# A change to a kernel

A Trainium2 kernel in raw Bass. Each change is traced through the code before it is run; then its result is given, and at the end why.

## The inputs

From the reference program:

~~~python
D_MODEL = 1024
BATCH = 1
SEQ = 256
DEPTH = 2
GRID_W = 64
CTX_LEN = 256
D_FF = 2816
CONV_WIDTH = 31
CONV_PAD = (CONV_WIDTH - 1) // 2
N_Q_HEADS = 16
N_KV_HEADS = 4
HEAD_DIM = 64
WINDOW = 128
BLOCK = 128
ROPE_BASE = 10000.0
NORM_EPS = 1e-6
N_MOD = 9
N_CONV_LAYERS = (DEPTH + 1) // 2
N_ATTN_LAYERS = DEPTH // 2
Q_DIM = N_Q_HEADS * HEAD_DIM
KV_DIM = N_KV_HEADS * HEAD_DIM
N_HEADS = D_MODEL // HEAD_DIM
MOBA_HEADS = N_HEADS // 2
DIL_HEADS = N_HEADS - MOBA_HEADS
MOBA_BLOCK = 256
MOBA_TOPK = 3
MOBA_QCHUNK = 16
DIL_PAIRS = ((128, 1), (512, 4), (2048, 16))
DIL_BLOCK = 128
NSA_HEADS = N_HEADS
NSA_GROUPS = 4
NSA_HPG = NSA_HEADS // NSA_GROUPS
NSA_CMP_LEN = 32
NSA_CMP_STRIDE = 16
NSA_CMP_HIDDEN = 2 * HEAD_DIM
NSA_SEL_BLOCK = 64
NSA_SEL_TOPN = 16
NSA_WINDOW = 512
NSA_WIN_BLOCK = 128
NSA_QCHUNK = 32
NSA_FORCE = 1.0e6
REL_BUCKETS = 32
REL_MAX_DIST = 2048
FFN_HIDDEN = -((-8 * D_MODEL) // (3 * 256)) * 256
PLE_DIM = 256
N_EVEN = (DEPTH + 1) // 2
def setup_inputs(seed=0):
    out = dict(first_inputs(seed))
    for name, value in second_inputs(seed + 1).items():
        if name != "x":
            out[name + "_2"] = value
    return out
def setup_inputs(seed=0):
    import zlib
    import numpy as np
    out = dict(_drawn_inputs(seed))
    spreads = {}
    factors = {'conv_pw1_b': 8.0,
     'conv_dw_b': 5.316,
     'conv_ln_b': 7.179,
     'conv_pw2_b': 4.038,
     'attn_sink': 8.0,
     'norm_mix_2': 8.0,
     'norm_ffn_2': 5.176,
     'norm_ple_2': 200.0,
     'qn_moba_2': 8.0,
     'kn_moba_2': 8.0,
     'qn_dil_2': 8.0,
     'kn_dil_2': 8.0,
     'qn_nsa_2': 8.0,
     'kn_cmp_2': 100.314,
     'kn_slc_2': 8.0,
     'kn_win_2': 8.0,
     'cmp_k_pos_2': 8.0,
     'cmp_k_b1_2': 64.0,
     'cmp_k_b2_2': 187.564,
     'cmp_v_pos_2': 24.371,
     'cmp_v_b1_2': 200.0,
     'cmp_v_b2_2': 64.0}
    for name, (base, spread) in spreads.items():
        noise = np.random.default_rng([zlib.crc32(name.encode()), seed]).standard_normal(out[name].shape)
        drawn = base * np.exp(spread * noise) if base else spread * noise
        out[name] = jnp.asarray(drawn.astype(out[name].dtype))
    for name, factor in factors.items():
        out[name] = (out[name] * factor).astype(out[name].dtype)
    return out
~~~

## The kernel

This version passes the check below. Parts that the changes do not touch are left out, as marked.

~~~python
from contextlib import ExitStack
import numpy as np
import concourse.bass as bass
from concourse import mybir
F32 = mybir.dt.float32
F32R = mybir.dt.float32r
ALU = mybir.AluOpType
ACT = mybir.ActivationFunctionType
AX = mybir.AxisListType
P = 128
D = 1024
DT = D // P
S = 256
# ... lines 14 to 17 left out
SLAB = SLAB_K * SLAB_N
FIRST, SECOND = slice(0, SLAB // 2), slice(SLAB // 2, SLAB)
# ... lines 20 to 94 left out
class Stage:
    def __init__(self, kind, slabs=0, T=S, mod=None, layer=0, ada=0, gate=None, how=None, gain=None, what=None):
        self.kind, self.slabs, self.T, self.mod, self.layer = kind, slabs, T, mod, layer
        self.ada, self.gate, self.how, self.gain, self.what = ada, gate, how, gain, what
        self.late, self.feeds, self.norm, self.both, self.direct = False, None, None, False, False
# ... lines 100 to 106 left out
def place_operands(plan):
    home = 0
    for st in plan:
        if st.kind == "norm":
            home = 0 if st.T == 2 * S and plan[plan.index(st) + 1].kind != "qkv" else 48
        st.home = home
        st.g_home = 80 if st.T == 2 * S else 0
def make_plan():
    st = [Stage("start"), Stage("ada", ada=10)]
    both = 2 * S
    for layer in range(2):
        st += [Stage("mods", mod=0, layer=layer, gate=None if layer else False),
               Stage("norm", T=both, how="mod", mod=0)]
# ... lines 120 to 122 left out
        st += [Stage("mods", mod=1, layer=layer),
               Stage("norm", T=both, how="mod", mod=1)]
        if layer == 1:
            st.insert(-1, Stage("mods", mod=2, layer=1))
        if layer == 0:
            st += [Stage("pw1", 8, T=both), Stage("conv"), Stage("pw2", 4, T=both, mod=1),
                   Stage("mods", mod=2, layer=0, gate=False),
                   Stage("norm", T=both, how="mod", mod=2),
                   Stage("up", 22, T=both, ada=22), Stage("mods", mod=2, layer=0, gate=True),
                   Stage("down", 12, T=both, mod=2)]
        else:
            st += [Stage("qkv", 6), Stage("att", what="window"), Stage("wo", 4, T=S, mod=1),
                   Stage("norm", T=S, how="mod", mod=2)]
            st += ffn_stages(1, S, mod=2)
    st[-1].both = True
    for layer in range(2):
        st += [Stage("norm", T=S, how="gain", gain=VCOL["norm_mix"] + DT * layer)]
        st[-1].both = layer == 0
        if layer == 0:
            st += [Stage("qknorm", 8, gain=VCOL["qk_gain_ab"]), Stage("att", 4, what="ab")]
        else:
            st += [Stage("nsa", len(NSA_ROWS), gain=VCOL["qk_gain_nsa"]), Stage("att", what="nsa")]
        st += [Stage("wo", 4, T=S, mod=None),
               Stage("norm", T=S, how="gain", gain=VCOL["norm_ffn"] + DT * layer)]
        st += ffn_stages(layer, S)
        st.insert(-1, Stage("pleload", layer=layer))
        st += [Stage("pleproj", 1, layer=layer), Stage("norm", T=S, how="gain", gain=VCOL["norm_ple"] + DT * layer),
               Stage("plegate", 4, layer=layer)]
    st += [Stage("end")]
    for i, norm in enumerate(st):
        if norm.kind == "norm" and norm.how == "gain" and st[i + 1].kind in ("up", "plegate"):
            before = [s for s in st[:i] if s.kind in ("down", "wo")][-1]
            norm.late, st[i + 1].late, before.feeds = True, True, norm
            st[i + 1].norm = norm
    for i, norm in enumerate(st):
        if norm.kind == "norm" and st[i - 1].kind == "plegate":
            st[i - 1].next_norm, norm.carried = norm, True
        if norm.kind == "norm" and not norm.late:
# ... lines 161 to 163 left out
            if st[j].kind in ("down", "pw2", "wo"):
                st[j].direct = norm.direct = True
# ... lines 166 to 168 left out
def plan_with_counts():
    at = dict(up=0, rs=0, inv=0, direct=0, add=0, n=0, m=0, u=0, h=0, sq=0, sum=0, std=0, g=0, q=0, att=0, qk=0, gp=0, ple=0)
    plan = make_plan()
    made, before = 0, None
    for st in plan:
        st.made = made
        st.add0, st.up0, st.rs0 = at["add"], at["up"], at["rs"]
        st.n0, st.m0, st.g0, st.q0, st.qk0, st.att0 = at["n"], at["m"], at["g"], at["q"], at["qk"], at["att"]
        st.gp0, st.ple0, st.inv0, st.direct0 = at["gp"], at["ple"], at["inv"], at["direct"]
        st.u0, st.h0, st.sq0, st.sum0, st.std0 = at["u"], at["h"], at["sq"], at["sum"], at["std"]
        at["n"] += st.slabs
        groups = dict(up=22, pw1=8, down=4, pw2=4, wo=4, plegate=4, pleproj=2, conv=2)
        at["m"] += st.slabs if st.kind in ("qkv", "qknorm", "nsa", "att") else groups.get(st.kind, 0)
# ... lines 182 to 187 left out
        elif st.kind == "norm":
            st.items = 2 * DT if (st.how == "mod" and st.T == 2 * S) else DT
            st.shared = st.how == "gain" and not st.late
            if not st.late:
                at["u"] += st.items // 2 if st.shared else st.items
            at["up"] += st.items // 2 if st.shared else 0
            at["rs"] += 0 if st.how == "mod" else 1
            at["inv"] += 0 if st.late else 1
            at["h"] += st.items if st.how != "final" else 0
            made = st.items
# ... lines 198 to 206 left out
        elif st.kind in ("qknorm", "nsa"):
            heads = len(NSA_HEADS) if st.kind == "nsa" else st.slabs
# ... lines 209 to 211 left out
        if st.kind in ("down", "pw2", "wo", "ada"):
            at["sq"] += 4
            at["add"] += 3 if st.direct else 4
            at["direct"] += 1 if st.direct else 0
        if st.kind in ("norm", "conv"):
            st.summed = st.kind == "norm" and before in ("down", "pw2", "wo", "ada")
# ... lines 218 to 221 left out
        if st.kind not in ("mods", "pleload", "pleproj"):
# ... lines 223 to 253 left out
def build(nc, slabs_d, x_d, vec_d, const_d, w2_d, tab_d, hot_d, rope_d, mask_d, p_d, out_d, stop_after=None):
    plan, NS = plan_with_counts()
    if stop_after is not None:
        end = plan[stop_after]
        end.kind = "end"
        plan = plan[:stop_after] + [end]
        NS = plan[-2].n0 + plan[-2].slabs + 2
# ... lines 261 to 263 left out
    with ExitStack() as ctx:
# ... lines 265 to 270 left out
        raw = sb("raw", [P, 2, SLAB])
        whi = sb("whi", [P, 2, SLAB], F32R)
        wlo = sb("wlo", [P, 2, SLAB], F32R)
# ... lines 274 to 359 left out
        hi_half = sem("hi_half")
        hi_ready = sem("hi_ready")
        lo_half = sem("lo_half")
        lo_ready = sem("lo_ready")
# ... lines 364 to 463 left out
        def raw_of(n, cols):
            return raw[:, n % 2, cols]
        def place(st, k):
            return (k // 2, k % 2) if st.items == 2 * DT else (k, 0)
# ... lines 468 to 471 left out
        def turn_bank(st, u):
            if st.what == "ab":
# ... lines 474 to 506 left out
        def _(sp):
# ... lines 508 to 516 left out
            def slab_behind_slab(n, row, i=0):
                sp.wait_ge(lo_ready, n - 1 + 2 * i)
# ... lines 519 to 522 left out
            def ada_behind_slab(a, row, n, i=0):
                sp.wait_ge(lo_ready, n + 1 + 2 * i)
# ... lines 525 to 527 left out
                    slab_behind_slab(first, first + ahead + 2 * i, i)
                    slab_behind_slab(first + 1, first + 1 + ahead + 2 * i, i)
                if (last - first) % 2:
                    slab_behind_slab(last - 1, last - 1 + ahead)
            at = 0
            for st in plan:
                if st.kind != "up" or not st.ada:
                    continue
                n, a, turns = st.n0, st.q0, st.ada // 2
                row = n + a
                if n:
                    slabs_behind(at, n, a)
                    slab_behind_slab(n, row + 1)
                    slab_behind_slab(n + 1, row + 3)
                else:
                    slab_behind_ada(0, row + 1, 0)
                    slab_behind_ada(1, row + 3, 1)
                    for j in range(2):
                        sp.dma_start(ada_raw[:, EXTRA - 2 + j, :], slabs_d[row + 2 * j])\
                            .then_inc(ada_landed[EXTRA - 2 + j], 16)
                    slab_behind_slab(2, row + 5)
                    slab_behind_slab(3, row + 7)
                    n, a, row, turns = n + 2, a + 2, row + 4, turns - 1
                ada_behind_slab(a, row, n)
                with sp.Fori(0, turns - 1) as i:
                    slab_behind_ada(n + 2, row + 5 + 4 * i, a, i)
                    ada_behind_slab(a + 1, row + 2 + 4 * i, n + 1, i)
                    slab_behind_ada(n + 3, row + 7 + 4 * i, a + 1, i)
                    ada_behind_slab(a + 2, row + 4 + 4 * i, n + 2, i)
                at, b, row = n + 2 * turns, a + 2 * turns, row + 4 * turns
                slab_behind_ada(at, row, b - 2)
                ada_behind_slab(b - 1, row - 2, at - 1)
                slab_behind_ada(at + 1, row + 1, b - 1)
                at += 2
            nsa = [st for st in plan if st.kind == "nsa"][0]
            slabs_behind(at, nsa.n0, b)
            for p, row in enumerate(NSA_ROWS):
                slab_behind_slab(nsa.n0 + p, nsa.n0 + row + b)
            slabs_behind(nsa.n0 + nsa.slabs, NS, b + 2)
            x_final(sp, plan[-1])
            sp.dma_start(out_d, x[:, :, 0:S]).then_inc(stored, 16)
            sp.wait_ge(stored, 16)
        @block.gpsimd
        def _(pool):
            nc.gpsimd.memset(eps[:, :], EPS).then_inc(eps_ready, 1)
            nc.gpsimd.memset(tab[:, :], 1.0).then_inc(eps_ready, 1)
            nc.gpsimd.memset(cwin[:, :, :], 0.0).then_inc(eps_ready, 1)
            nc.gpsimd.memset(eps_sq[:, :], EPS * EPS).then_inc(eps_ready, 1)
            pool.sem_inc(acc_free[0], 1)
            pool.sem_inc(acc_free[1], 1)
            pool.sem_inc(qk_done, 2)
            pool.sem_inc(s_free, 4)
            pool.sem_inc(pv_done, 2)
            pool.sem_inc(o_lo, 2)
            pool.sem_inc(pt_ready, 2)
            pool.sem_inc(t_ready, 6)
            pool.sem_inc(g_lo, 1)
            pool.sem_inc(g_prod, 1)
            pool.sem_inc(sq_added, 1)
            pool.wait_ge(eps_ready, 4)
            pool.dma_start(tab[0:32, :], tab_d).then_inc(loaded, 16)
            pool.dma_start(hot[:, :], hot_d).then_inc(loaded, 16)
            pool.wait_ge(lines_ready, 2)
            pool.dma_start(lines_d, lines[:, :]).then_inc(lines_done, 16)
            pool.wait_ge(lines_done, 16)
# ... lines 593 to 598 stand in the diff
                for k in range(1, st.items, 2):
                    if k >= 4:
                        pool.wait_ge(h_ready, st.h0 + k - 3)
                    nc.gpsimd.tensor_tensor(ub[:, k % 4, :], x[:, k, 0:S], rs[:, 0:S], ALU.mult).then_inc(u_pool, 1)
            go, skewed = 0, False
# ... lines 604 to 609 stand in the diff
                    pool.dma_start(skew_d, bass.AP(lines_d.tensor, 0, [[0, P], [1, NH * 768]])).then_inc(skew_done, 16)
                if st.kind == "qkv":
                    go += 1
                    pool.wait_ge(pool_go, go)
                    pool.dma_start(rope[:, :, :], rope_d.rearrange("p (a t) -> p a t", a=4)).then_inc(rope_landed, 16)
                    pool.dma_start(mask[:, :, :], mask_d.rearrange("p (a t) -> p a t", a=2)).then_inc(rope_landed, 16)
                if st.kind in ("qknorm", "nsa"):
                    go += 1
                    pool.wait_ge(pool_go, go)
                    ab = st.kind == "qknorm"
                    if not ab:
                        for kv in range(2):
                            pool.dma_start(mlp[:, kv, :], slabs_d[st.n0 + st.q0 + MLP_ROW + kv])\
                                .then_inc(mlp_landed[kv], 16)
# ... lines 624 to 629 stand in the diff
                        nc.gpsimd.memset(sc[:, :, :], 0.0).then_inc(vm_zero, 1)
                if st.kind == "nsa":
                    pool.wait_ge(vm_zero, 3)
                    pool.wait_ge(cmp_dve, 3)
                    for hl in range(4):
                        pool.dma_start(Vm[32 * hl:32 * hl + NCMP, hl:NH:4, :], vcmp[0:NCMP, :, :])\
                            .then_inc(vm_landed, 16)
                if st.kind == "pleload":
                    if st.layer:
                        pool.wait_ge(p_split, 2 * st.layer)
                    pool.dma_start(ptok[:, :, :], p_d[st.layer]).then_inc(p_landed, 16)
        @block.scalar
        def _(act):
            step = Steps(act, act_step)
            act.dma_start(vec[:, :], vec_d).then_inc(vec_landed, 16)
            act.dma_start(const[:, :], const_d).then_inc(const_landed, 16)
            act.dma_start(w2[:, :], w2_d).then_inc(const_landed, 16)
            def hi(n, i=0, per=0, halves=(0, 1)):
                if n >= NS:
                    return
                act.wait_ge(slab_landed[n % 2], landed(n) + i * (8 * per))
                for half in halves:
                    cols, used, ready = ((FIRST, half_used, hi_half), (SECOND, slab_used, hi_ready))[half]
                    if n >= 2:
                        act.wait_ge(used, n - 1 + i * per)
                    nc.scalar.activation(whi[:, n % 2, cols], raw_of(n, cols), ACT.Copy).then_inc(ready, 1)
            spares = iter(range(32))
            def preload(func):
                at = next(spares)
                nc.scalar.activation(spare[:, at:at + 1], eps[:, :], func)
            def start(st):
                act.wait_ge(vec_landed, 16)
                act.wait_ge(eps_ready, 4)
                nc.scalar.activation(cwin[:, :, 2], vec[:, VCOL["c"]:VCOL["c"] + DT], ACT.Silu).then_inc(c_ready, 1)
                nc.scalar.activation(cwin[:, :, 3], vec[:, VCOL["c_ctx"]:VCOL["c_ctx"] + DT], ACT.Silu)\
                    .then_inc(c_ready, 1)
            def ada_rows(st, p, i=0):
                swap = st.kind == "ada"
                act.wait_ge(ada_used, 2 * p + 2 + 2 * i)
                if p >= 2:
                    act.wait_ge(row_turned, p - (1 if swap else 0) + i)
                nc.scalar.activation(arow[:, p % 2 if swap else 0, :], ada_bank(st, p)[:, 0:SLAB_N], ACT.Copy)\
                    .then_inc(row_ready, 1)
            def squares(st, first, last):
                for c in range(first, last):
                    if c >= 2:
                        act.wait_ge(sum_done, st.sum0 + c - 1)
                    nc.scalar.activation(sq[:, c % 2, 0:st.T], x[:, c, 0:st.T], ACT.Square).then_inc(sq_ready, 1)
            def root(st):
                act.wait_ge(sum_done, st.sum0 + (1 if st.summed else DT))
                if st.late:
                    nc.scalar.activation(rs[:, 0:st.T], sums[:, 0:st.T], ACT.Sqrt, bias=eps[:, 0:1],
                                         scale=1.0 / D).then_inc(std_ready, 1)
                    return
                if st.both:
                    nc.scalar.activation(rs_tok[:, 2:4], tok_sums[:, 2:4, 0], ACT.Sqrt, bias=eps[:, 0:1],
                                         scale=1.0 / (D * ROOT_EPS * ROOT_EPS))
                n = st.T // P
                nc.scalar.activation(rs_tok[:, 0:n], tok_sums[:, 0:n, 0], ACT.Sqrt,
                                     bias=(eps_sq if st.both else eps)[:, 0:1], scale=1.0 / D).then_inc(std_ready, 1)
            def ada(st):
                for p in range(st.ada // 2):
                    if p == 4:
                        root(opening)
                        continue
# ... lines 695 to 738 left out
            def residual(st):
                ks = st.slabs // 4
# ... lines 741 to 756 left out
                def half(i):
                    for c in range(2):
                        for kk in range(ks):
                            if kk == ks - 1 and st.direct:
                                hi(st.n0 + 2 + ks * c + kk, i, 2 * ks, halves=(0,))
                            if kk == ks - 1 and st.direct and (i, c) == (1, 1):
# ... lines 763 to 781 left out
                            hi(st.n0 + 2 + ks * c + kk, i, 2 * ks,
                               halves=(1,) if kk == ks - 1 and st.direct else (0, 1))
# ... lines 784 to 787 left out
            def norm(st):
# ... lines 789 to 801 left out
                if st.direct:
                    hi(st.n0 + 1, halves=(1,))
                if st.shared:
# ... lines 805 to 807 left out
                for k in range(st.items):
                    if not st.shared:
# ... lines 810 to 814 left out
                    c, s = (k // 2, k % 2) if st.items == 2 * DT else (k, 0)
# ... lines 816 to 826 left out
                    if st is opening and k in (2, 3, 6, 8):
                        hi(int(k > 5), halves=((0,) if k in (2, 6) else (1,)))
# ... lines 829 to 919 left out
            def qknorm(st):
                n, m = st.n0, st.m0
                with act.Fori(0, st.slabs // 2) as i:
# ... lines 923 to 1027 left out
            def att(st):
# ... lines 1029 to 1057 left out
                ab = st.what == "ab"
                if ab:
# ... lines 1060 to 1062 left out
                if ab:
# ... lines 1064 to 1066 left out
                for u in range(0, UNITS, 2):
                    if ab and u % 8 == 0 and u:
# ... lines 1069 to 1076 left out
                    if ab and u % 8 in (2, 4):
                        hi(st.n0 + u // 8 + 2, halves=(u % 8 // 4,))
# ... lines 1079 to 1083 left out
                    if st.what == "nsa" and u in (4, 6):
                        hi(st.n0, halves=(u // 6,))
                    if not ab and u in (10, 12):
                        hi(st.n0 + 1, halves=(u // 12,))
# ... lines 1088 to 1116 left out
            run = dict(start=start, ada=ada, up=up, down=residual, pw2=residual, wo=residual, norm=norm, pw1=pw1,
# ... lines 1118 to 1123 left out
        def _(dve):
            step = Steps(dve, dve_step)
            def lo(n, i=0, per=0, halves=(0, 1)):
                if n >= NS:
                    return
                for half in halves:
                    cols, ready, low = ((FIRST, hi_half, lo_half), (SECOND, hi_ready, lo_ready))[half]
                    dve.wait_ge(ready, n + 1 + i * per)
                    nc.vector.tensor_tensor(wlo[:, n % 2, cols], raw_of(n, cols),
                                            whi[:, n % 2, cols].bitcast(F32), ALU.subtract).then_inc(low, 1)
# ... lines 1134 to 1149 left out
                dve.wait_ge(std_ready, st.std0 + 1)
                if st.late:
                    nc.vector.reciprocal(rs[:, 0:st.T], rs[:, 0:st.T]).then_inc(rs_ready, 1)
                else:
                    n = 4 if st.both else st.T // P
                    nc.vector.reciprocal(rs_tok[:, 0:n], rs_tok[:, 0:n]).then_inc(inv_ready, 1)
            def ada(st):
                for g in range(4):
                    dve.wait_ge(sq_ready, st.sq0 + g + 1)
                    dve.wait_ge(sq_added, st.add0 + g + 1)
                    nc.vector.tensor_tensor(prod[:, :, :], prod[:, :, :], sq[:, :, :], ALU.add).then_inc(sq_added, 1)
                inverse(opening)
                mods(plan[2], st.q0 + 8)
                nc.vector.memset(junk[:, :], 0.0).then_inc(mods_read, 1)
            def mods(st, rows=None):
                if st is plan[2] and rows is None:
                    return
                dve.wait_ge(row_turned, (rows or st.q0) // 2)
                gate = st.gate
                first = 24 * st.mod
                def sums_of(dst, tile):
                    M = Mod[:, 144 * st.layer + 2 * tile:144 * st.layer + 2 * tile + 2 * DT]
                    b = VCOL["ada_b"] + 72 * st.layer + tile
                    step.done(nc.vector.tensor_tensor(dst, M.rearrange("p (a b) -> p a b", b=2),
                                                      across(vec[:, b:b + DT], 2, 2), ALU.add))
                if gate is not True:
                    g = VCOL["norm_g"] + DT * (3 * st.layer + st.mod)
                    sums_of(mB[:, st.mod], first)
                    sums_of(mA[:, st.mod], first + DT)
                    step.done(nc.vector.scalar_tensor_tensor(mA[:, st.mod], mA[:, st.mod], 1.0,
                                                             across(vec[:, g:g + DT], 2, 2), ALU.add, ALU.mult))
                if gate is not False:
                    sums_of(mG[:, st.mod], first + 2 * DT)
                    if st.mod != 1:
                        step.done(nc.vector.tensor_scalar(mG[:, st.mod], mG[:, st.mod], 0.5, None, ALU.mult))
            def norm(st):
                if st.late:
                    inverse(st)
                    return
                x_final(dve, st)
                hhi, hlo = operand(st)
                if st is not opening:
                    inverse(st)
                if st.shared:
                    dve.wait_ge(rs_ready, st.rs0 + 1)
                else:
                    dve.wait_ge(rs_spread, st.inv0 + 1)
                def scaled(k):
                    scaled_row(nc.vector, st, k).then_inc(u_ready, 1)
                def low(k):
                    c, s = place(st, k)
                    cols = slice(S * s, S * s + S)
                    dve.wait_ge(h_hi, st.h0 + k + 1)
                    if st.how == "mod":
                        ins = nc.vector.scalar_tensor_tensor(hlo[:, c, cols], ub[:, k % 4, :],
                                                             mB[:, st.mod, c, s:s + 1],
                                                             hhi[:, c, cols].bitcast(F32), ALU.add, ALU.subtract)
                    elif k % 2:
                        ins = nc.vector.scalar_tensor_tensor(hlo[:, c, cols], ub[:, k % 4, :], gain_of(st, c),
                                                             hhi[:, c, cols].bitcast(F32), ALU.mult, ALU.subtract)
                    else:
                        ins = nc.vector.tensor_tensor(hlo[:, c, cols], ub[:, k % 4, :],
                                                      hhi[:, c, cols].bitcast(F32), ALU.subtract)
                    ins.then_inc(h_ready, 1)
                for k in (0, 2) if st.shared else (0, 1, 2):
# ... lines 1215 to 1221 stand in the diff
                    if k + 3 < st.items and (k % 2 or not st.shared):
                        if k:
                            dve.wait_ge(h_ready, st.h0 + k)
# ... lines 1225 to 1230 stand in the diff
                scale = across(rs[:, 0:S], 2)
                ghi, glo = gated_operand(st)
                dve.wait_ge(rs_ready, st.rs0)
                with dve.Fori(0, 11) as i:
                    lo(n + 2, i, 2, (0,))
                    dve.wait_ge(slab_used, n + 1 + 2 * i)
                    nc.vector.tensor_tensor(gate_sb[:, :, 0:S], a, scale, ALU.mult).then_inc(acc_free[m % 2], 1)
                    lo(n + 2, i, 2, (1,))
                    lo(n + 3, i, 2, (0,))
                    dve.wait_ge(slab_used, n + 2 + 2 * i)
                    nc.vector.tensor_tensor(prod[:, :, S:2 * S], b, scale, ALU.mult).then_inc(acc_free[(m + 1) % 2], 1)
                    dve.wait_ge(acc_free[(m + 1) % 2], freed(m + 1) + i)
                    dve.wait_ge(silu_done, st.gp0 + 1 + i)
                    dve.wait_ge(g_lo, st.g0 + 1 + i)
                    nc.vector.tensor_tensor(prod[:, :, 0:S], gate_sb[:, :, S:2 * S], prod[:, :, S:2 * S], ALU.mult)\
                        .then_inc(g_prod, 1)
                    lo(n + 3, i, 2, (1,))
                    dve.wait_ge(g_hi, st.g0 + 1 + i)
                    tiles = bass.ds(2 * i, 2)
                    nc.vector.tensor_tensor(glo[:, tiles, 0:S], prod[:, :, 0:S], ghi[:, tiles, 0:S].bitcast(F32),
                                            ALU.subtract).then_inc(g_lo, 1)
            def up(st):
                if st.late:
                    up_late(st)
                    return
                both = st.ada // 2
                ghi, glo = gated_operand(st)
                for first, count, ada in ((0, both, True), (both, 11 - both, False)):
                    if not count:
                        continue
                    n = st.n0 + 2 * first
                    m = st.m0 + 2 * first
                    T = st.T
                    with dve.Fori(0, count) as i:
                        lo(n + 2, i, 2)
                        lo(n + 3, i, 2, (0,))
                        dve.wait_ge(acc_free[m % 2], freed(m) + i)
                        dve.wait_ge(slab_used, n + 2 + i * 2)
                        dve.wait_ge(g_lo, st.g0 + first + 1 + i)
                        nc.vector.tensor_tensor(prod[:, :, 0:T], gate_sb[:, :, 0:T], acc[:, (m + 1) % 2, :, 0:T],
                                                ALU.mult).then_inc(acc_free[(m + 1) % 2], 1)
                        lo(n + 3, i, 2, (1,))
                        dve.wait_ge(g_hi, st.g0 + first + 1 + i)
                        tiles = bass.ds(2 * first + 2 * i, 2)
                        nc.vector.tensor_tensor(glo[:, tiles, 0:T], prod[:, :, 0:T],
                                                ghi[:, tiles, 0:T].bitcast(F32), ALU.subtract).then_inc(g_lo, 1)
            def residual(st):
                ks = st.slabs // 4
                hhi, hlo = operand(st.feeds or st)
                xf = x[:, :, :].rearrange("p a b -> p (a b)")
                mGf = mG[:, :, :, :].rearrange("p a b c -> p (a b c)")
                wide = 2 * S if st.both else st.T
                dve.wait_ge(g_lo, st.g0 + 1)
                step.done(nc.vector.memset(prod[:, :, 0:wide], 0.0))
                if st.kind == "pw2":
                    b2 = VCOL["pw2_b"]
                    step.done(nc.vector.tensor_tensor(gb[:, :, :], mG[:, 1], across(vec[:, b2:b2 + DT], 2, 2), ALU.mult))
                    for c in range(DT):
                        for s in range(2):
                            ins = nc.vector.tensor_scalar(x[:, c, S * s:S * s + S], x[:, c, S * s:S * s + S],
                                                          gb[:, c, s:s + 1], None, ALU.add)
                    step.done(ins)
                def half(i):
                    for c in range(2):
                        m = st.m0 + c
                        for kk in range(ks):
                            n = st.n0 + ks * c + kk
                            last = st.direct and (i, c, kk) == (1, 1, ks - 1)
                            if kk == ks - 1:
                                if st.direct:
                                    lo(n + 2, i, 2 * ks, halves=(0,))
# ... lines 1302 to 1319 left out
                                if st.feeds:
                                    for t in range(2):
# ... lines 1322 to 1324 left out
                                        nc.vector.scalar_tensor_tensor(
                                            hlo[:, tile, 0:S], x[:, tile, 0:S], vec[:, bass.ds(g + 4 * i, 1)],
                                            hhi[:, tile, 0:S].bitcast(F32), ALU.mult, ALU.subtract)\
# ... lines 1328 to 1332 left out
                            lo(n + 2, i, 2 * ks, halves=(1,) if kk == ks - 1 and st.direct else (0, 1))
# ... lines 1334 to 1349 left out
            def u_low(j):
                e = j - PE_TILES[0]
                dve.wait_ge(u_split, e + 1)
                nc.vector.tensor_tensor(ulo[:, 2 * e:2 * e + 2, :], ub2[:, 2 * j:2 * j + 2, :],
                                        uhi[:, 2 * e:2 * e + 2, :].bitcast(F32), ALU.subtract).then_inc(ulo_ready, 1)
            def pw1(st):
# ... lines 1356 to 1359 left out
                nc.vector.tensor_tensor(tap_lo[:, :], vec[:, w:w + CONV_W * len(PE_TILES)], tap_hi[:, :].bitcast(F32),
                                        ALU.subtract).then_inc(tap_split, 1)
                a, b = st.m0 % 2, (st.m0 + 1) % 2
                for i in range(4):
                    if i:
                        chain(23 * i - 23, 23 * i - 11)
                    lo(st.n0 + 2 + 2 * i)
                    if i:
                        chain(23 * i - 11, 23 * i)
                    if i == 3:
                        u_low(5)
                    dve.wait_ge(acc_free[a], freed(st.m0) + i)
                    dve.wait_ge(slab_used, st.n0 + 2 + 2 * i)
                    for t in range(2):
                        at = VCOL["pw1_b"] + t + 2 * i
                        ins = nc.vector.scalar_tensor_tensor(
                            ub2[:, 2 * t + 4 * i:2 * t + 4 * i + 2, PAD:PAD + S],
                            acc[:, b, t, :].rearrange("p (s t) -> p s t", s=2), vec[:, at:at + 1],
                            gate_sb[:, t, :].rearrange("p (s t) -> p s t", s=2), ALU.add, ALU.mult)
                    ins.then_inc(acc_free[b], 1)
                    lo(st.n0 + 3 + 2 * i)
            def conv(st):
                hhi, hlo = operand(st)
                u_low(6)
                u_low(7)
                chain(69, CHAIN)
                dve.wait_ge(mean_done, 1)
                step.done(nc.vector.tensor_scalar(rs[:, :], B[2][:, :], 1.0 / D, None, ALU.mult))
                for c in range(DT):
                    nc.vector.tensor_tensor(v[:, c, :], v[:, c, :], rs[:, :], ALU.subtract).then_inc(d_ready, 1)
                dve.wait_ge(std_ready, st.std0 + 1)
                step.done(nc.vector.reciprocal(rs[:, :], rs[:, :]))
                def scaled(c):
                    g = VCOL["ln_g"] + c
                    nc.vector.scalar_tensor_tensor(v[:, c, :], v[:, c, :], vec[:, g:g + 1], rs[:, :],
                                                   ALU.mult, ALU.mult).then_inc(u_ready, 1)
                scaled(0)
                scaled(1)
                for c in range(DT):
                    dve.wait_ge(h_hi, st.h0 + c + 1)
                    nc.vector.tensor_tensor(hlo[:, c, :], sq[:, c % 2, :], hhi[:, c, :].bitcast(F32), ALU.subtract)\
                        .then_inc(h_ready, 1)
                    if c + 2 < DT:
                        scaled(c + 2)
            def qkv(st):
                let_pool_load()
                for c in range(6):
                    if c < 5:
                        lo(st.n0 + c + 2)
                    if c == 0:
                        dve.wait_ge(rope_landed, 32)
                        continue
                    j = c - 1
                    t = QK[:, 2 * j:2 * j + 2, :] if j < 4 else kraw[:, :, 0:S]
                    cos, sin = rope[:, 2 * (j // 4), :], rope[:, 2 * (j // 4) + 1, :]
                    tmp = prod[:, 0, :].rearrange("p (a b) -> p a b", a=2)
                    dve.wait_ge(rot_done, j + 1)
                    nc.vector.tensor_tensor(tmp, B[1 + j % 2][:, :].rearrange("p (a b) -> p a b", a=2),
                                            across(sin, 2), ALU.mult).then_inc(rope_done, 1)
                    step.done(nc.vector.tensor_tensor(t, t, across(cos, 2), ALU.mult))
                    dve.wait_ge(rope_done, j + 1)
                    step.done(nc.vector.tensor_tensor(t, t, tmp, ALU.add))
            def qknorm(st):
                let_pool_load()
                n = st.n0
# ... lines 1425 to 1432 stand in the diff
                        tiles = QK[:, bass.ds(2 * c + 4 * i, 2), :]
                        nc.vector.scalar_tensor_tensor(
                            tiles, tiles, vec[:, bass.ds(st.gain + c + 2 * i, 1)],
# ... lines 1436 to 1441 stand in the diff
                st = [s for s in plan if s.kind == "qknorm"][0]
                c, cols = i // 2, slice(S * (i % 2), S * (i % 2) + S)
                dve.wait_ge(std_ready, st.std0 + c + 7)
                step.done(nc.vector.reciprocal(prod[:, c, cols], prod[:, c, cols]))
                g = st.gain + 6 + c
                step.done(nc.vector.scalar_tensor_tensor(QK[:, 12 + i, :], QK[:, 12 + i, :], vec[:, g:g + 1],
                                                         prod[:, c, cols], ALU.mult, ALU.mult))
                if i % 2:
                    nc.vector.memset(junk[:, :], 0.0).then_inc(qk_done, 1)
            def nsa(st):
                n, m = st.n0, st.m0
                let_pool_load()
                def blocks(kv):
                    dve.wait_ge(acc_free[(m + kv) % 2], freed(m + kv))
                    r = craw[:, kv, 0, 0:1]
                    base = [list(r.ap[0])]
                    src = bass.AP(r.tensor, r.offset, base + [[1, 16], [S, NKV], [16, NCMP]])
                    pos = vec[:, VCOL["cmp_pos"] + 16 * kv:VCOL["cmp_pos"] + 16 * kv + 16]
                    pos = bass.AP(pos.tensor, pos.offset, [list(pos.ap[0]), [1, 16], [0, NKV], [0, NCMP]])
                    dst = blk[:, kv].rearrange("p l (t c) -> p l t c", t=NKV)[:, :, :, 0:NCMP]
                    nc.vector.tensor_tensor(dst, src, pos, ALU.add).then_inc(cmp_dve, 1)
                def head_norm(p):
                    h, j = NSA_HEADS.index(p), NSA_ROWS[p]
                    dve.wait_ge(std_ready, st.std0 + h + 1)
                    step.done(nc.vector.reciprocal(prod[:, h % 2, :], prod[:, h % 2, :]))
                    tiles = QK[:, 2 * j:2 * j + 2, :]
                    nc.vector.scalar_tensor_tensor(
                        tiles, tiles, vec[:, st.gain + j:st.gain + j + 1],
                        prod[:, h % 2, :].rearrange("p (a b) -> p a b", a=2), ALU.mult, ALU.mult).then_inc(qk_done, 1)
                lo(n + K0)
                dve.wait_ge(vm_zero, 3)
                blocks(0)
                lo(n + K1)
                blocks(1)
                lo(n + Q0)
                head_norm(K0)
                lo(n + Q1)
                head_norm(K1)
                dve.wait_ge(qk_done, 2 + st.qk0 + 2)
                for j in range(8):
                    g = j % 4
                    ins = nc.vector.tensor_copy(kd[64:P, j, :],
                                                QK[64 * (g % 2):64 * (g % 2) + 64, 8 + 2 * (j // 4) + g // 2, :])
                ins.then_inc(kd_dve, 1)
                lo(n + Q2)
                dve.wait_ge(cmp_pe, 2)
                nc.vector.tensor_tensor(vcmp[:, :, :], B[3][0:16, 0:256].rearrange("p (a b) -> p a b", a=4),
                                        across(w2[0:16, 192:256], 4), ALU.add).then_inc(cmp_dve, 1)
                lo(n + Q3)
                dve.wait_ge(cmp_act, 2)
                step.done(nc.vector.reciprocal(kcr[:, :], kcr[:, :]))
                kf = kcmp[:, :, :].rearrange("p a b -> p (a b)")
                nc.vector.scalar_tensor_tensor(kf, kf, vec[:, VCOL["kn_cmp"]:VCOL["kn_cmp"] + 1], kcr[:, :],
                                               ALU.mult, ALU.mult).then_inc(cmp_dve, 1)
                head_norm(Q0)
                lo(n + GT)
                head_norm(Q1)
                lo(n + V0)
                head_norm(Q2)
                head_norm(Q3)
                lo(n + V1)
                dve.wait_ge(bias_landed, 64)
                for q, ncol, at in ((0, 7, P + 31), (1, NCMP, 31)):
                    pc = Pc[:, q, :, 0:ncol]
                    for par in range(2):
# ... lines 1507 to 1512 left out
                    nc.vector.tensor_tensor(pc, pc, across(cst[:, 0, :], ncol, 2), ALU.subtract).then_inc(cmp_dve, 1)
# ... lines 1514 to 1523 left out
            def att(st):
# ... lines 1525 to 1574 left out
                def out_lo(pair):
                    dve.wait_ge(o_hi, A0 // 4 + pair + 1)
                    nc.vector.tensor_tensor(olo[:, pair, :], out_bank(st, pair)[:, 0:S],
                                            ohi[:, pair, :].bitcast(F32), ALU.subtract).then_inc(o_lo, 1)
# ... lines 1579 to 1582 left out
                for u in range(0, UNITS, 2):
# ... lines 1584 to 1589 left out
                    if st.what == "ab" and 12 <= u < 20:
# ... lines 1591 to 1594 left out
                    if st.what == "ab" and 2 <= u < 10:
                        late_head_norm(u // 2 - 1)
                    if st.what == "ab" and u % 8 in (4, 6):
                        lo(st.n0 + u // 8 + 2, halves=(u % 8 // 6,))
                    if nsa and u in (6, 8):
                        lo(st.n0, halves=(u // 8,))
                    if st.what != "ab" and u in (12, 14):
                        lo(st.n0 + 1, halves=(u // 14,))
                out_lo(DT - 2)
                out_lo(DT - 1)
            def pleload(st):
                phi, plo = ple_operand(st)
                dve.wait_ge(p_split, 2 * st.layer + 1)
                nc.vector.tensor_tensor(plo, ptok[:, :, :], phi.bitcast(F32), ALU.subtract).then_inc(p_split, 1)
            def pleproj(st):
                lo(st.n0 + 2)
            def plegate(st):
                dve.wait_ge(rs_ready, st.rs0)
                for c in range(4):
# ... lines 1614 to 1623 left out
                    lo(n + 2)
            run = dict(start=start, ada=ada, mods=mods, up=up, down=residual, pw2=residual, wo=residual, norm=norm,
# ... lines 1626 to 1631 left out
        def _(pe):
# ... lines 1633 to 1636 left out
            def w_at(n, a, b):
                return whi[:, n % 2, a:b], wlo[:, n % 2, a:b]
            def slab_there(n, i=0, per=0):
                pe.wait_ge(lo_half, n + 1 + i * per)
            def second_half(n, i=0, per=0):
                pe.wait_ge(lo_ready, n + 1 + i * per)
# ... lines 1643 to 1662 left out
            def tokens_of(n, m, op, count, cols=SLAB_N, i=0, per=0, behind_first=None):
                hhi, hlo = op
                for tt in range(count):
# ... lines 1666 to 1669 left out
                    for k in range(SLAB_K):
# ... lines 1671 to 1677 left out
                        nc.tensor.matmul(o, hhi[:, k, ks], whi[:, n % 2, a:a + cols], start=(k == 0), stop=False)
                        nc.tensor.matmul(o, hlo[:, k, ks], whi[:, n % 2, a:a + cols], start=False, stop=False)
                        ins = nc.tensor.matmul(o, hhi[:, k, ks], wlo[:, n % 2, a:a + cols], start=False,
# ... lines 1681 to 1731 left out
            def turned_sums(st):
# ... lines 1733 to 1737 left out
                for c in range(2):
                    ins = token_sums(st, prod, c, c == 0, c == 1 and not st.direct)
                if st.direct:
# ... lines 1741 to 1767 left out
            def norm(st):
# ... lines 1769 to 1789 left out
            def up_late(st):
# ... lines 1791 to 1793 left out
                tiles_of(n, m, operand(st), S, paced=st, mid=st.norm).then_inc(slab_used, 1)
# ... lines 1795 to 1831 left out
            def residual(st):
                ks = st.slabs // 4
# ... lines 1834 to 1900 left out
            def qknorm(st):
                n, m = st.n0, st.m0
                with pe.Fori(0, st.slabs // 2) as i:
# ... lines 1904 to 1990 left out
            def att(st):
                A0 = 32 * st.att0
                win, nsa = st.what == "window", st.what == "nsa"
                ab = st.what == "ab"
                hhi, hlo = operand(st)
                if ab:
# ... lines 1997 to 2012 left out
                def value_step(c, step):
# ... lines 2014 to 2023 left out
                    nc.tensor.matmul(o, hhi[:, k, rows], whi[:, n % 2, a:a + S], start=(step == 0), stop=False)
                    nc.tensor.matmul(o, hlo[:, k, rows], whi[:, n % 2, a:a + S], start=False, stop=False)
                    ins = nc.tensor.matmul(o, hhi[:, k, rows], wlo[:, n % 2, a:a + S], start=False,
# ... lines 2027 to 2031 left out
                def scores(u):
# ... lines 2033 to 2035 left out
                    if ab and u % 8 == 0:
                        pe.wait_ge(qk_done, 2 + st.qk0 - 3 + u // 8)
                    if ab and u == 0:
# ... lines 2039 to 2052 left out
                def turned(u):
                    q = rows_of(u)
                    if not ab and u == 0:
                        x_final(pe, st)
                    pe.wait_ge(p_ready, A0 + u + 1)
                    pe.wait_ge(pt_ready, A0 + u + (2 if ab and u < 26 else 1))
                    if ab and u == 25:
# ... lines 2060 to 2090 left out
                if ab:
# ... lines 2092 to 2094 left out
                for u in range(0, UNITS, 2):
                    if u + 6 < UNITS:
                        scores(u + 6)
                    for v in (u, u + 1):
                        turned(v)
                        if ab and v < 24:
# ... lines 2101 to 2129 left out
            run = dict(start=start, ada=ada, norm=norm, up=up, pw1=pw1, down=residual, pw2=residual, wo=residual,
# ... lines 2131 to 2206 left out
def arrays_of(z):
    z = {k: np.asarray(v) for k, v in z.items()}
# ... lines 2209 to 2211 left out
    out = dict(
        slabs=stream(z), x_in=tok.reshape(2 * S, DT, P).transpose(2, 1, 0), vec=vectors(z),
        const=small_constants(), w2=w2, tab=z["rel_bias_2"], hot=line_tables(), rope=rope_tables(),
        mask=window_mask(), p=z["p_2"][:, 0].reshape(2, S, 2, P).transpose(0, 3, 2, 1))
    return {"in_" + k: np.ascontiguousarray(v, dtype=np.float32) for k, v in out.items()}
def kernel(**inputs):
# ... lines 2218 to 2221 left out
    args = [nc.dram_tensor(k, a.shape, F32, kind="ExternalInput").ap() for k, a in arrays.items()]
# ... lines 2223 to 2226 left out
~~~

## The check

Each version is built for the chip and then run in the instruction-level simulator with its race detector on. The run must end, and the outputs must be finite and agree with the reference within bounds. A version can fail by a data race, a semaphore race, a deadlock, NaN or inf, wrong values, a read of memory that it has not written, or a refusal by the build. The simulator fills memory that was never written with NaN and refuses most reads of bytes that still belong to an earlier tile. The race detector takes semaphore waits and drains, with what follows from them, as order. Queue order serves between TensorE's matmuls and transposes, except in the row-tile case below; on another engine it does not order a compute instruction's write after an earlier compute instruction's read, whatever the distance. It also counts as data races, when nothing orders them, two engines on one PSUM bank and 32-partition quadrant, reads included; two matmuls from different row tiles of one tiling mode into one bank and quadrant; and two Pool instructions in which different Q7 cores both read or both write the same 16 partitions, the cores being counted from each operand's start partition. A wait on an engine's compute instruction covers its earlier compute instructions. Most reads of SBUF or PSUM bytes last written under another tensor's name are refused, padding included.

## Change 1, to the kernel above

~~~diff
--- before.py
+++ after.py
@@ -593,6 +593,11 @@
             def bias_rows(heads, kind):
                 return bass.AP(skew_d.tensor, 384 * (2 * heads.start + kind) + 127,
                                [[2 * NH * 384 - 1, P], [768, len(heads)], [1, S]])
+            def second_low(n):
+                pool.wait_ge(hi_ready, n + 1)
+                pool.wait_ge(lo_ready, n)
+                nc.gpsimd.tensor_tensor(wlo[:, n % 2, SECOND], raw_of(n, SECOND), whi[:, n % 2, SECOND].bitcast(F32),
+                                        ALU.subtract).then_inc(lo_ready, 1)
             def norm_share(st):
                 x_final(pool, st)
                 pool.wait_ge(rs_ready, st.rs0 + 1)
@@ -604,6 +609,8 @@
             for st in plan:
                 if st.kind == "norm" and st.shared:
                     norm_share(st)
+                if st.kind == "norm" and st.direct and not st.shared:
+                    second_low(st.n0 + 1)
                 if st.kind == "down" and not skewed:
                     skewed = True
                     pool.wait_ge(slab_used, st.n0)
@@ -624,6 +631,9 @@
                     pool.wait_ge(skew_done, 16)
                     pool.dma_start(bt[:, 0:8, :], bias_rows(range(0, 8), 0)).then_inc(bias_landed, 16)
                     pool.dma_start(bt[:, 8:16, :], bias_rows(range(8, 16), 1 if ab else 0)).then_inc(bias_landed, 16)
+                    if ab:
+                        for i in range(st.slabs // 2 - 1):
+                            second_low(st.n0 + 3 + 2 * i)
                     if not ab:
                         nc.gpsimd.memset(Vm[:, :, :], 0.0).then_inc(vm_zero, 1)
                         nc.gpsimd.memset(Pc[:, :, :, :], 0.0).then_inc(vm_zero, 1)
@@ -1215,7 +1225,7 @@
                     scaled(k)
                 for k in range(st.items):
                     low(k)
-                    if st.direct and k == (5 if st.items == 2 * DT else 3):
+                    if st.direct and st.shared and k == 3:
                         lo(st.n0 + 1, halves=(1,))
                     if st is opening and k in (3, 4):
                         lo(0, halves=(k - 3,))
@@ -1225,6 +1235,8 @@
                         scaled(k + 3)
                 if st is opening:
                     lo(1)
+                if st.direct and not st.shared:
+                    dve.wait_ge(lo_ready, st.n0 + 2)
             def up_late(st):
                 n, m = st.n0, st.m0
                 a, b = acc[:, m % 2, :, 0:S], acc[:, (m + 1) % 2, :, 0:S]
@@ -1425,8 +1437,9 @@
                 loops = st.slabs // 2 - 1
                 with dve.Fori(0, loops) as i:
                     step.loop(i, 2)
+                    dve.wait_ge(lo_ready, n + 2 + 2 * i)
                     lo(n + 2, i, 2)
-                    lo(n + 3, i, 2)
+                    lo(n + 3, i, 2, halves=(0,))
                     for c in range(2):
                         dve.wait_ge(std_ready, st.std0 + c + 1 + 2 * i)
                         step.done(nc.vector.reciprocal(prod[:, c, :], prod[:, c, :]))
@@ -1436,6 +1449,7 @@
                             prod[:, c, :].rearrange("p (a b) -> p a b", a=2), ALU.mult, ALU.mult)\
                             .then_inc(qk_done, 1)
                 step.end(2, loops)
+                dve.wait_ge(lo_ready, n + 8)
                 lo(n + 8)
                 lo(n + 9)
             def late_head_norm(i):
~~~

### Trace

1. The hunks in order.
   - Pool gains `second_low(n)`: it waits `hi_ready >= n+1` and `lo_ready >= n`, reads `raw` and `whi` SECOND of slot n%2, writes `wlo` SECOND, and increments `lo_ready`.
   - Pool calls it with `st.n0 + 1` at each direct norm that is not shared.
   - Pool calls it in the "ab" qknorm for n+3, n+5 and n+7, after the `bt` DMAs.
   - DVE norm: the SECOND `lo(st.n0+1)` stays only for shared norms.
   - DVE norm end: a wait for `lo_ready >= n0+2` if direct and not shared.
   - DVE qknorm loop: a wait for `n+2+2i`, `lo(n+2)` whole, and `lo(n+3)` with FIRST only.
   - DVE qknorm end: a wait for `n+8` before `lo(n+8)` and `lo(n+9)`.

2. Legality. `raw`, `whi` and `wlo` are SBUF tensors of 128 partitions, and the Trainium skill (GPSIMD Engine Reference) bars Pool only from PSUM. Operand types and the subtract match the DVE instruction, and `whi` is bitcast in the same way. No buffer is added.

3. Count of `lo_ready` in qknorm, with n = st.n0 and eight slabs, so `loops = 3`. On entry slabs up to n+1 are low, so the count is n+2.
   - Trip 0: DVE passes n+2, and `lo(n+2)` raises the count to n+3. Pool waits n+3 and raises it to n+4.
   - Trip 1: DVE waits n+4, and `lo(n+4)` gives n+5. Pool gives n+6.
   - Trip 2: DVE waits n+6 and gives n+7. Pool gives n+8.
   - After the loop DVE waits n+8, then gives n+9 and n+10.
   
   Each increment by one engine follows a wait on the other's last increment, so each value has exactly one possible author. No semaphore race arises here.

4. Count in norm. Residual ends with `last` skipping SECOND of slab n0+1. Pool waits `lo_ready >= n0+1`, set by the DVE for slab n0, and makes n0+2. DVE waits n0+2 before any later stage can call `lo`. The opening norm follows "ada", while `direct` is set only behind "down", "pw2" or "wo", so its `lo(0)` and `lo(1)` are untouched. The count closes.

5. Could Pool's write to `wlo` collide with PE still reading slab n-2 in that slot? ACT's SECOND hi waits `slab_used >= n-1` before `.then_inc(ready, 1)` on `hi_ready`, and Pool waits `hi_ready >= n+1`. That wait covers PE's slab n-2. The same wait covers the landing of `raw` and the write of `whi`. Closed.

6. Could Pool hang? In qknorm, `second_low(n+3)` sits behind `pool_go` and `skew_done`. The DVE calls `let_pool_load()` before its loop, and `skew_done` comes from a Pool DMA issued around the first "down". Nothing printed makes these depend on the qknorm slabs that Pool now takes (n+3, n+5 and n+7). At a direct norm Pool needs slab n0's low half, from DVE residual, and ACT's `hi(st.n0 + 1, halves=(1,))`, neither of which needs Pool in the printed lines. No cycle is seen.

7. Who else relied on `lo_ready`? PE takes the first halves through `lo_half` (`slab_there`) and the second through `lo_ready`, so PE is served. SP refills `raw` in `slab_behind_slab(n, row, i)` after `sp.wait_ge(lo_ready, n - 1 + 2 * i)`. That wait must protect every reader of the old slab in that slot: ACT's two hi instructions, the FIRST low and the SECOND low. Before the change both low halves ran on DVE, FIRST ahead of SECOND, so the SECOND increment covered the FIRST read. Does Pool's increment still cover it?

8. Trip 0 of qknorm, slab n+3. The DVE stream is:
   - `lo(n+2)` FIRST, then SECOND, with `lo_ready` reaching n+3;
   - `lo(n+3, i, 2, halves=(0,))`, which waits `hi_half >= n+4`, reads `raw[:, (n+3)%2, FIRST]` and increments `lo_half`.
   
   Pool's `second_low(n+3)` waits `lo_ready >= n+3`, an increment attached to the instruction before the FIRST low of n+3. It also waits `hi_ready >= n+4`, from ACT. It does not wait on `lo_half`. So Pool can run beside or ahead of the DVE's FIRST low and bring `lo_ready` to n+4.

9. Could `hi_ready >= n+4` carry the DVE's FIRST read of n+3 indirectly? The SECOND hi of n+3 waits `slab_used >= n+2`, meaning slab n+1 consumed. PE consumes slab n+1 before it needs `lo_half` of n+3. The ACT qknorm body is left out. The printed `hi` holds no wait on `lo_half`, and in the passing order the DVE needed `hi_ready` n+4 directly after its FIRST low, so no later DVE instruction can stand behind it. The printed lines supply no such order.

10. The refill of that slot is slab n+5: `slab_behind_slab` waits `lo_ready >= (n+5)-1 = n+4`, exactly Pool's increment. qknorm's slabs lie in the range of `slabs_behind(at, nsa.n0, b)`, so this helper serves them. The DMA's own line is left out, but the landed slab must go to `raw[:, (n+5)%2, :]`, the slot of n+3, whose FIRST columns the DVE may still be reading. SP's earlier wait, n+3 for slab n+4, covers the DVE only through SECOND of n+2. The four lines after the wait have to hold this DMA and all of `slab_behind_ada`, which leaves little space for a `lo_half` wait.

11. Middle and last trips: slab n+5 is read FIRST by the DVE, with slab n+7's DMA waiting `lo_ready >= n+6` from Pool. Slab n+7 is read FIRST, with slab n+9's DMA waiting n+8 from Pool. The DVE's next wait on `lo_ready` orders the DVE after Pool and does not order SP after the DVE. The same gap appears three times.

12. The norm site has the same shape: FIRST low of n0+1 runs in residual after slab n0's SECOND. There ACT's SECOND hi may sit behind `root`, whose `sum_done` follows DVE additions made after that FIRST low. The ACT lines that decide it are left out, so nothing is concluded there.

13. Weighing. The counts hold, the operands are legal and no cycle shows. The unprotected pair is the DVE's read of `raw` FIRST for n+3 (likewise n+5 and n+7) against SP's DMA write of n+5 (n+7, n+9). The DMA is released by a Pool increment that follows neither that read nor its `lo_half`. Values would often come out right, since the DVE usually finishes before the DMA lands, but a detector that works from semaphore order should report it. The forecast is a data race on `raw`.

Verdict before the run: it fails with a data race (chance of passing: 8 in 100).

### Result

The version failed with a data race.

~~~text
RaceCondition: Single-core race (core 0)
WRITE(raw) without proper synchronization with prior op READ(raw) which is DVE instruction #1126, but this WRITE is only synchronized with DVE instructions through #1125. The current op is SDMA packets on HWDGE queue of SP (qSPDynamicHW) engines 0,1,2,3,4,5,6,7,8,9,10,11,12,13,14,15 (#236 on engine 0).
Prior Instruction I-4964 : DVE TensorTensor wait:S[hi_half]>=R[DVE_tmp_4961] out=[dt.float32r@wlo_set+2048:[[4096, 128], [1, 1024]]] in=[dt.float32@raw_set+2048:[[4096, 128], [1, 1024]], dt.float32@whi_set+2048:[[4096, 128], [1, 1024]]] op=AluOpType.subtract  update:S[lo_half]++1
Current Instruction I-342 :  SP DMACopy out=[dt.float32@raw_set+2048:[[4096, 128], [1, 2048]], R64[SP_bcreg0_lo:SP_bcreg0_hi]] in=[dt.float32@in_slabs_set:R[SP_tmp_340][[2048, 128], [1, 2048]], R64[SP_bcreg0_lo:SP_bcreg0_hi]] queue=qSPDynamicHW mode=Copy oob_is_err=True cce_op=AluOpType.bypass single_packet=False ant_dge_precooked=True  update:S[slab_landed1]+=16
  Fil
~~~

## Trying a fix

Steps 8 and 10 found it: DVE #1125 is the SECOND low of n+2, #1126 the FIRST low of n+3 on slot 1. Pool's `lo_ready` increment frees SP's write to `raw` but never waits for `lo_half`. The shared `second_low` mends both call sites.

~~~diff
--- before.py
+++ after.py
@@ -597,4 +597,5 @@
                 pool.wait_ge(hi_ready, n + 1)
                 pool.wait_ge(lo_ready, n)
+                pool.wait_ge(lo_half, n + 1)
                 nc.gpsimd.tensor_tensor(wlo[:, n % 2, SECOND], raw_of(n, SECOND), whi[:, n % 2, SECOND].bitcast(F32),
                                         ALU.subtract).then_inc(lo_ready, 1)
~~~

FIRST of slab n is the DVE's increment of `lo_half` to n+1, so Pool's increment of `lo_ready` now follows that read and SP's refill inherits the order. The DVE issues this FIRST low before any wait on Pool's next count, at both sites, so no printed cycle arises. Counts stay unchanged. The remaining risk is a left-out dependency or a second fault that the race hid; passing is likely. Chance of passing: 84 in 100.

The patched version passed the check.

The run confirms that one wait in `second_low` clears the reported race and leaves no fault the check finds; the patched version was not run on a chip. It cures the fault. It gives up only the overlap of Pool's SECOND low with the DVE's FIRST low of the same slab. A `lo_half` wait in SP's `slab_behind_slab` would also order the reported refill (not run); whether it would cover every refill at the norm site rests on left-out lines. The message names no stage, so "n+3" is inferred, and the norm site was not tested alone.

## Why change 1 failed

The deciding rule comes from the check: semaphore waits and drains make order, and a wait on an engine's compute instruction covers its earlier compute instructions. A refill has to be ordered behind every reader of the slot. Before the change the DVE raised `lo_ready` itself, after its FIRST low of the same slab, so SP's one wait covered both reads.

A chip is exposed too: engines and DMA synchronise only through semaphores. By the Trainium skill's page on SBUF, two-input DVE instructions and Pool reads share a port, so the DVE's read may be held until Pool ends, just as the refill is released (not run).

The trace in hindsight. Steps 7, 8 and 10 decided it, and they hold. Steps 9, 10 and 12 rested on left-out ACT, SP and residual lines. The message settles that the refill lands on FIRST and that no hidden chain through ACT orders it. Step 12's norm site stays open in the failing version; the patched version calls the same repaired `second_low` there. Step 13's remark that values "would often come out right" was a guess, not run.

To carry over. When the last of several reads of a buffer moves to another engine together with the semaphore that frees the buffer, check that the new engine's increment follows the reads left behind, not merely the previous count of that semaphore, or that the refill is ordered after those reads in some other way.
